# A change to a kernel

A Trainium2 kernel in raw Bass. Each change is traced through the code before it is run; then its result is given, and at the end why.

## The inputs

From the reference program:

~~~python
D_MODEL = 1024
BATCH = 1
SEQ = 256
DEPTH = 2
MIX_W = D_MODEL // 4
N_BRANCH = 4
CHUNK = 64
EPS = 1e-6
ROPE_BASE = 10000.0
CONV_K = 4
RET_HEADS = 4
RET_DK = MIX_W // RET_HEADS
RET_DV = MIX_W // RET_HEADS
SSD_HEADS = 4
SSD_P = MIX_W // SSD_HEADS
SSD_N = 128
SSD_GROUPS = 2
SSD_CONV_CH = MIX_W + 2 * SSD_GROUPS * SSD_N
GLA_HEADS = 4
GLA_DK = MIX_W // (2 * GLA_HEADS)
GLA_DV = MIX_W // GLA_HEADS
GLA_RANK = 16
GLA_TAU = 16.0
ML_HEADS = 4
ML_DK = MIX_W // ML_HEADS
ML_DV = MIX_W // ML_HEADS
D_FF = 2816
N_EXPERTS = 8
TOP_K = 2
EXPERT_FF = 2816
IN_SIZES = (
    MIX_W, MIX_W, MIX_W, MIX_W,
    MIX_W, SSD_CONV_CH, SSD_HEADS,
    GLA_HEADS * GLA_DK, GLA_HEADS * GLA_DK, MIX_W, MIX_W, GLA_RANK,
    2 * MIX_W, MIX_W, MIX_W, ML_HEADS, ML_HEADS,
    N_BRANCH * D_MODEL,
)
IN_COLS = sum(IN_SIZES)
Q_BLOCK = 128
NEG_INF = -1e30
MLA_HEADS = 8
QK_NOPE = 64
QK_ROPE = 32
V_HEAD = 64
Q_LORA = 256
KV_LORA = 128
ROPE_THETA = 10000.0
POOL_GROUPS = 4
def setup_inputs(seed=0):
    out = dict(first_inputs(seed))
    for name, value in second_inputs(seed + 1).items():
        if name != "x":
            out[name + "_2"] = value
    return out
def setup_inputs(seed=0):
    import zlib
    import numpy as np
    out = dict(_drawn_inputs(seed))
    spreads = {}
    factors = {'ret_norm_g': 4.864,
     'gla_norm_g': 2.789,
     'ml_conv_b': 3.07,
     'ml_b_i': 64.0,
     'ml_norm_g': 8.0,
     'g_cq_2': 5.71,
     'g_ckv_2': 3.471}
    for name, (base, spread) in spreads.items():
        noise = np.random.default_rng([zlib.crc32(name.encode()), seed]).standard_normal(out[name].shape)
        drawn = base * np.exp(spread * noise) if base else spread * noise
        out[name] = jnp.asarray(drawn.astype(out[name].dtype))
    for name, factor in factors.items():
        out[name] = (out[name] * factor).astype(out[name].dtype)
    return out
~~~

## The kernel

This version passes the check below. Parts that the changes do not touch are left out, as marked.

~~~python
import math
import numpy as np
from contextlib import ExitStack
import concourse.bass as bass
from concourse import mybir
F32 = mybir.dt.float32
F32R = mybir.dt.float32r
I32 = mybir.dt.int32
U32 = mybir.dt.uint32
ALU = mybir.AluOpType
ACT = mybir.ActivationFunctionType
AX = mybir.AxisListType
P = 128
STEP, LINE = 8, 16
T = 2
S = T * P
D = 1024
KD = D // P
# ... lines 19 to 21 left out
NBR = 4
FF = 2816
FC = 256
NF = FF // FC
# ... lines 26 to 28 left out
RQ, RV, RG, SZ, SX, SB, SC, SDT = 0, 512, 768, 1024, 1280, 1536, 1792, 2048
# ... lines 30 to 38 left out
NSLOT = 3
SLOTW = KD * 528
GU_W, DN_W = KD * 2 * FC, 2 * D
PIECE = 1024
NPIECE = 4
GU_PIECES, DN_PIECES = KD * 2 * FC // PIECE, 2 * D // PIECE
def pieces(c):
    return (GU_PIECES + DN_PIECES) * c - DN_PIECES * (c > 0)
ALL_PIECES = (GU_PIECES + DN_PIECES) * NF
# ... lines 48 to 50 left out
def shape_constants():
# ... lines 52 to 79 left out
    off, at, cols = 0, {}, []
    for k, v in parts.items():
        at[k] = (off, off + v.shape[1])
# ... lines 83 to 85 left out
def shape_constants2():
# ... lines 87 to 94 left out
    off, at, cols = 0, {}, []
    for k, v in parts.items():
        at[k] = (off, off + v.shape[1])
# ... lines 98 to 106 left out
CHUNKS1 = [
# ... lines 108 to 116 left out
CHUNK_PIECES = [sum(cols[1::2]) * KD // PIECE for cols, _ in CHUNKS1]
HEAD_PIECES = sum(CHUNK_PIECES[:6])
# ... lines 119 to 126 left out
BR_ORDER = (1, 3, 0, 2)
def bank_jobs1():
    jobs = [("turn", k) for k in range(4)]
    for c, (_, js) in enumerate(CHUNKS1):
        jobs += [("proj", c, j) for j in range(len(js))]
        if c == 1:
            jobs += [("ga",), ("narrow",)]
    gate = lambda b, h: [("gate", b, h, i) for i in range(T)]
    merge = lambda b, h: [("merge", b, h, i) for i in range(T)]
    jobs += gate(0, 0) + gate(0, 1)
    for b in (1, 2):
        jobs += gate(b, 0) + [("yturn", b - 1)] + gate(b, 1) + merge(b - 1, 0) + merge(b - 1, 1)
    jobs += [("yturn", 2)] + gate(3, 0) + merge(2, 0) + gate(3, 1) + merge(2, 1) + [("yturn", 3)] + merge(3, 0) + merge(3, 1)
    jobs += [("turn", 4 + k) for k in range(4)] + [("wout", h, i) for h in range(2) for i in range(T)]
    jobs += [("turn", 8 + k) for k in range(4)]
    return jobs
def bank_jobs2():
    gate = lambda b, *ns: [("gate", b, n // 2, n % 2) for n in ns]
    merge = lambda b: [("merge", b, h, i) for h in range(2) for i in range(T)]
    jobs = [("turn", k) for k in range(4)]
    for c, (_, _, js) in enumerate(CHUNKS2):
        jobs += [("proj", c, j) for j in range(len(js))]
    jobs += gate(0, 0, 1, 2, 3) + gate(1, 0, 1) + merge(0) + gate(1, 2, 3) + merge(1)
    jobs += gate(2, 0, 1) + [("yturn", 2, 0)] + gate(2, 2, 3) + merge(2)
    jobs += gate(3, 0, 1) + [("yturn", 3, 0), ("yturn", 3, 1)] + gate(3, 2, 3) + merge(3)
    jobs += [("turn", 4 + k) for k in range(4)] + [("wout", h, i) for h in range(2) for i in range(T)]
# ... lines 153 to 179 stand in the diff
        self.dve0 = dve_base + layer * n_dve
        self.end = (self.fill0 + len(jobs), self.act0 + n_act, self.dve0 + n_dve)
        self.index = {j: n for n, j in enumerate(jobs)}
    def filled(self, job):
        return self.fill0 + self.index[job] + 1
# ... lines 185 to 190 stand in the diff
    cdram = nc.inline_tensor(cvals, name="shape_constants")
    cvals2, cat2 = shape_constants2()
# ... lines 193 to 195 left out
    with ctx:
        def in_lines(stack, name, shape, dt):
            tensor = stack.enter_context(nc.sbuf_tensor(name, shape, dt))
            if -(-math.prod(shape[1:]) // STEP) * STEP % LINE:
                stack.enter_context(nc.sbuf_tensor(name + "_rest", [P, STEP], F32))
# ... lines 201 to 203 left out
        def sem(name):
            return ctx.enter_context(nc.semaphore(name))
        ring = sb("ring", [P, 2, SLOTW])
# ... lines 207 to 230 left out
        gT = sb("gT", [P, S])
        table = sb("table", [1, MAXPASS + 1], I32)
        with ExitStack() as mixers_memory:
            def mix(name, shape, dt=F32):
                return in_lines(mixers_memory, name, shape, dt)
            u_ret = mix("u_ret", [P, T, 1024])
            u_gla = mix("u_gla", [P, T, 4 + 2 * MW])
            u_ml = mix("u_ml", [P, T, ML_O + MW + 8])
            ch_in = mix("ch_in", [P, 13, S])
            conv = mix("conv", [P, 10, S])
            probs = mix("probs", [P, NH, 384])
            xdt = mix("xdt", [P, T, MW])
            y = mix("y", [P, T, MW])
            yT = mix("yT", [P, 2, 2, S])
        third_gu = sb("third_gu", [P, GU_W])
        down_w = sb("down_w", [P, NSLOT, DN_W])
        sb("down_rest", [P, 112])
# ... lines 248 to 253 stand in the diff
            return low_rows[:, k % 2, (k // 2) * S:(k // 2 + 1) * S]
        def hT_lo_pair(q):
# ... lines 256 to 259 left out
        ident, tri, ones, after = const("ident"), const("tri"), const("ones"), const("after")
# ... lines 261 to 319 left out
        probsT = ch_in[:, 4:10].rearrange("p b s -> p (b s)").rearrange("p (h n) -> p h n", h=4)
        sgu_w = ch_in[:, 10:12].rearrange("p b s -> p (b s)").rearrange("p (g j) -> p g j", g=4)
        merged_flat = merged[:].rearrange("p t d -> p (t d)")
        up_v = gates[:, 1, 0, 0:AH * VH]
        sgu_wT = scratch[:].rearrange("p (g i) -> p g i", g=4)
        pool_w = soft[:].rearrange("p t n -> p (t n)")[:, 0:P].rearrange("p (a d) -> p a d", a=2)
        poolT, sguT, attT = yT[:, 0], yT[:, 1], ch_in[:, 0:4]
        y_sgu = u_gla[:, :, 0:MW]
        y_att = u_ret[:, :, 0:512]
        mx, nmx, sums, rsum = (small[:, 88 + 8 * n:96 + 8 * n] for n in range(4))
        lat_s, lat_m, lat_r = small[:, 120:126], small[:, 126:130], small[:, 130:134]
        pb = [ctx.enter_context(nc.psum_tensor(f"pb{n}", [P, 512], F32)) for n in range(4)]
# ... lines 332 to 337 stand in the diff
        squares, xn_ready = sem("squares"), sem("xn_ready")
        half_ready, half_turned, tile_down = sem("half_ready"), sem("half_turned"), sem("tile_down")
        half_squares, narrow_in = sem("half_squares"), sem("narrow_in")
        rows_turned, perch_ready, ea_ready = sem("rows_turned"), sem("perch_ready"), sem("ea_ready")
        x_ready = sem("x_ready")
        ident_in, tables_in, first_gain_in, rstd_ready = sem("ident_in"), sem("tables_in"), sem("first_gain_in"), sem("rstd_ready")
        pre_gain_in, ffn_gain_in = sem("pre_gain_in"), [sem(f"ffn_gain_in{k}") for k in range(2)]
        conv_raw, conv_ready = sem("conv_raw"), sem("conv_ready")
        alpha_mm, sp_abs, sp_exp, soft_ready = sem("alpha_mm"), sem("sp_abs"), sem("sp_exp"), sem("soft_ready")
        cums_mm, g_ready, e_ready, xs_mm, xdt_ready = (sem(s) for s in ("cums_mm", "g_ready", "e_ready", "xs_mm", "xdt_ready"))
        wseg_ready, seg_mm, seg_exp = sem("wseg_ready"), sem("seg_mm"), sem("seg_exp")
        scores_mm, probs_ready, pv_mm, o_read, y_ready = (sem(s) for s in ("scores_mm", "probs_ready", "pv_mm", "o_read", "y_ready"))
        et_mm, mt_ready, mbc_mm, ml_arg, ml_exp, em_ready, negm_ready = (sem(s) for s in (
            "et_mm", "mt_ready", "mbc_mm", "ml_arg", "ml_exp", "em_ready", "negm_ready"))
        rot_ready, qkt_mm, qkt_ready = sem("rot_ready"), sem("qkt_mm"), sem("qkt_ready")
        gla_arg, gla_exp, gla_kq, gla_mm, gla_put = (sem(s) for s in ("gla_arg", "gla_exp", "gla_kq", "gla_mm", "gla_put"))
        merged_ready = sem("merged_ready")
        gu_mm, silu_done, h_ready, ht_mm, ht_hi, ht_ready = (sem(s) for s in (
            "gu_mm", "silu_done", "h_ready", "ht_mm", "ht_hi", "ht_ready"))
        w_hi_ready, w_split, w_used, hT_split = (sem(s) for s in ("w_hi_ready", "w_split", "w_used", "hT_split"))
        pool_split, hT_hi_ready, hT_mix_split, mT_hi_ready, up_in = (sem(s) for s in (
            "pool_split", "hT_hi_ready", "hT_mix_split", "mT_hi_ready", "up_in"))
        mask_in, pool_set = sem("mask_in"), sem("pool_set")
        e_hi_ready, e_split, e_used, xg_hi_ready = (sem(s) for s in ("e_hi_ready", "e_split", "e_used", "xg_hi_ready"))
        router_in, logits_mm, ex_arg, ex_ready = sem("router_in"), sem("logits_mm"), sem("ex_arg"), sem("ex_ready")
        both_ready, rank_mm, diag_ready, quad_mm, table_ready = (sem(s) for s in (
            "both_ready", "rank_mm", "diag_ready", "quad_mm", "table_ready"))
        sel_ready, gather_mm, xg_ready, selT_ready, scatter_mm, ys_ready = (sem(s) for s in (
            "sel_ready", "gather_mm", "xg_ready", "selT_ready", "scatter_mm", "ys_ready"))
        e_arrived = [sem(f"e_arrived{n}") for n in range(NSLOT)]
        e_silu, e_h, e_ht_mm, e_ht_hi, e_ht = (sem(s) for s in ("e_silu", "e_h", "e_ht_mm", "e_ht_hi", "e_ht"))
        zero_ready, moe_mm, sel_step = sem("zero_ready"), sem("moe_mm"), sem("sel_step")
# ... lines 370 to 374 left out
        cst2_in, sgu_in, pool_in_sem = sem("cst2_in"), sem("sgu_in"), sem("pool_in")
        lat_ready, latT_mm, latT_ready, qn_mm, qn_ready, kn_mm, kn_ready, qrv_mm, qrv_ready, q_rot_ready, qrT_mm, qrT_ready = (sem(s) for s in (
            "lat_ready", "latT_mm", "latT_ready", "qn_mm", "qn_ready", "kn_mm", "kn_ready", "qrv_mm", "qrv_ready", "q_rot_ready", "qrT_mm", "qrT_ready"))
        pooled_mm, pooled_ready, poolT_mm, poolT_ready, convT_ready = (sem(s) for s in (
            "pooled_mm", "pooled_ready", "poolT_mm", "poolT_ready", "convT_ready"))
        sgu_turned, sgu_wT_ready, vn_ready, sgu_mm, y_sgu_ready = (sem(s) for s in (
            "sgu_turned", "sgu_wT_ready", "vn_ready", "sgu_mm", "y_sgu_ready"))
        att_mm, att_max, att_exp, probsT_mm, probsT_ready, av_mm, y_att_ready = (sem(s) for s in (
            "att_mm", "att_max", "att_exp", "probsT_mm", "probsT_ready", "av_mm", "y_att_ready"))
# ... lines 384 to 390 stand in the diff
            base = BK[-1].end
        PC = Pieces()
# ... lines 393 to 411 stand in the diff
                n_used += 1
                used_at[m] = n_used
        def place_used(m):
            return (filled, closing[m]) if m in closing else (w_used, used_at[m])
        items, find, source = [], {}, {}
        uses = [0] * NSLOT
        turn_of = [0]
        def ring_slot():
            s = turn_of[0] % 2
            turn_of[0] += 1
            return s
        def add_item(key, s, loads, free):
            uses[s] += 16 * len(loads)
            find[key] = (s, uses[s])
            items.append((s, loads, free))
        def gu_slot(s):
            return ring[:, s, 0:GU_W] if s < 2 else third_gu[:]
        def by_k(w, lo, n):
            return ring_view, w[:, lo:lo + n].rearrange("(k p) n -> p k n", p=P)
        def ring_view(s, src):
            k, n = src.shape[1:]
# ... lines 433 to 440 stand in the diff
            return gu_slot(s).rearrange("p (k g n) -> p k g n", k=KD, g=2)[:, :, 1]
        def down_view(s, src):
            return down_w[:, s].rearrange("p (k n) -> p k n", k=2)
        def split_item(L, key, w, lo):
            s = ring_slot()
# ... lines 446 to 459 stand in the diff
                s = order[c % NSLOT]
                loads = []
                if c < NF:
                    loads += [(gate_view, w1[:, c * FC:(c + 1) * FC].rearrange("(k p) n -> p k n", p=P)),
# ... lines 464 to 468 left out
                last = (pieces(c + 1) if c < NF else ALL_PIECES) - 1
                add_item(("ffn", u, c), s, loads, low_done(FFN[u] + last))
                for n, (pc, q) in enumerate(PIECE_LIST):
                    if pc == c:
                        src = gu_slot(s)[:, q * PIECE:(q + 1) * PIECE] if q < GU_PIECES else (
                            down_w[:, s, (q - GU_PIECES) * PIECE:(q - GU_PIECES + 1) * PIECE])
                        source[FFN[u] + n] = (src, find[("ffn", u, c)] if n == pieces(c) else None)
        for L in range(2):
            B = BK[L]
            w_in = a["w_in"][L]
            for c, (cols, _) in enumerate(CHUNKS1):
                split_item(L, ("proj", c), w_in, cols)
                if c == 1:
                    items.append(("narrow", L))
# ... lines 483 to 496 stand in the diff
                ffn_items(0, 0, a["ffn_w1"][0], a["ffn_w3"][0], a["ffn_w2"][0])
            else:
                items.append("experts")
# ... lines 500 to 530 left out
        GAINS = [(gain[:], first_gain_in, 16, None)]
# ... lines 532 to 560 left out
        def _(sp):
            for i in range(T):
                sp.dma_start(x[:, i], a["x"][0, i * P:(i + 1) * P, :]).then_inc(x_in[i], 16)
            last = [None] * NSLOT
            for item in items:
                if item == "experts":
# ... lines 567 to 570 left out
                    last = [None] * NSLOT
# ... lines 572 to 575 left out
                if item[0] == "narrow":
                    L, at = item[1], 0
# ... lines 578 to 594 left out
                s, loads, free = item
# ... lines 596 to 605 left out
        def _(pool):
            def low_parts(lo, hi):
                for m in range(lo, hi):
                    pool.wait_ge(w_hi_ready, m + 1)
                    nc.gpsimd.tensor_tensor(w_lo[:, m % NPIECE], source[m][0], w_hi[:, m % NPIECE].bitcast(F32),
                                            ALU.subtract).then_inc(pool_split, 1)
# ... lines 612 to 632 left out
            def load_gain(n, src):
# ... lines 634 to 638 left out
                pool.dma_start(place, src.partition_broadcast(P)).then_inc(landed, 16)
            for L in range(2):
# ... lines 641 to 643 left out
                for n, name in enumerate(("ret_norm_g", "ssd_norm_g", "gla_norm_g", "ml_norm_g")):
                    pool.dma_start(ygain[:, n * MW:(n + 1) * MW], a[name][L].partition_broadcast(P)).then_inc(ygain_in, 16)
# ... lines 646 to 652 stand in the diff
            pool.wait_ge(filled, BK[1].filled(("turn", 11)))
            pool.wait_ge(xn_ready, T * 4)
# ... lines 655 to 657 left out
            for l in range(2):
# ... lines 659 to 670 left out
                pool.wait_ge(filled, BK[L].filled(("turn", 3)))
                pool.dma_start(sgu_w, a["sgu_w_2"][l].rearrange("g i j -> i g j")).then_inc(sgu_in, 16)
                low_parts(MIX[L] + 4, MIX[L] + 8)
                pool.wait_ge(filled, BK[L].filled(("proj", 3, 1)))
# ... lines 675 to 683 left out
        def _(pe):
            mm, turn = nc.tensor.matmul, nc.tensor.transpose
            def weights(key):
                s, v = find[key]
                pe.wait_ge(arrived[s], v)
                return ring[:, s]
            def open_bank(B, job):
# ... lines 691 to 697 stand in the diff
                    bank = open_bank(B, ("turn", first + k))
                    for i in range(T):
# ... lines 700 to 704 left out
                    ins.then_inc(filled, 1)
            def turn_half(L, half):
                B = BK[L]
                for k in (2 * half, 2 * half + 1):
# ... lines 709 to 714 left out
                    ins.then_inc(half_turned if half == 0 else filled, 1)
# ... lines 716 to 735 left out
            def acted(B, job):
                who, v = B.emptied(job)
                pe.wait_ge(act_emptied if who == "act" else dve_emptied, v)
            def split_product(o, a_hi, a_lo, n, cols, start, stop):
                hi, lo = w_hi[:, n % NPIECE, cols], w_lo[:, n % NPIECE, cols]
                mm(o, a_hi, hi, start=start, stop=False)
                mm(o, a_lo, hi, start=False, stop=False)
                return mm(o, a_hi, lo, start=False, stop=stop)
            def split_by_tile(L, key):
                B = BK[L]
                for i in range(T):
                    it = slice(i * P, (i + 1) * P)
# ... lines 748 to 760 left out
            def split_jobs(L, key, qs):
                B = BK[L]
                for q in qs:
# ... lines 764 to 768 left out
                    for i in range(T):
                        it = slice(i * P, (i + 1) * P)
# ... lines 771 to 779 left out
            def chunk(L, c):
                B = BK[L]
                cols, js = CHUNKS1[c]
                width, count = sum(cols[1::2]), CHUNK_PIECES[c]
                ks = KD // count
                for q in range(count):
# ... lines 786 to 790 left out
                    for bank, (kind, _, off) in zip(banks, js):
                        for kk in range(ks):
                            k, at = q * ks + kk, kk * width + off
                            for half in range(2):
                                first, last = k == 0 and half == 0, k == KD - 1 and half == 1
                                if kind == "toks":
                                    it = slice(half * P, (half + 1) * P)
# ... lines 798 to 809 left out
            def narrow(L):
# ... lines 811 to 816 left out
                ins.then_inc(filled, 1)
# ... lines 818 to 821 left out
                ins.then_inc(filled, 1)
# ... lines 823 to 832 left out
            def y_turned(L, b):
                bank = open_bank(BK[L], ("yturn", b))
                pe.wait_ge(y_ready, 4 * L + b + 1)
                for kk in range(2):
                    for i in range(T):
# ... lines 838 to 852 stand in the diff
                return mm(bank[:, S:S + P], kT[:, P:S], qT[:, P:S], start=True, stop=True)
            def weigh_values(banks, v, w=64):
# ... lines 855 to 984 left out
            def ffn(u):
                for c in range(NF + 1):
# ... lines 987 to 994 left out
                    if c == NF:
                        pe.wait_ge(ht_ready, g)
                        for i in range(T):
                            it = slice(i * P, (i + 1) * P)
# ... lines 999 to 1010 left out
                    for n, (pc, q) in enumerate(PIECE_LIST):
# ... lines 1012 to 1021 left out
                        for i in range(T):
                            it = slice(i * P, (i + 1) * P)
# ... lines 1024 to 1130 left out
            def scores2(l, g):
                for hh in range(4):
                    h = 4 * g + hh
                    for n, (i, j) in enumerate(((0, 0), (1, 0), (1, 1))):
                        o = mb[hh][:, n * P:(n + 1) * P]
                        it, jt = slice(i * P, (i + 1) * P), slice(j * P, (j + 1) * P)
# ... lines 1137 to 1299 left out
                split_by_tile(L, ("wout", 1))
# ... lines 1301 to 1310 left out
        def _(act):
# ... lines 1312 to 1327 left out
            def empty(B, job, *moves):
                act.wait_ge(filled, B.filled(job))
                for dst, src, fn, sc in moves:
                    ins = f(dst, src, fn, scale=sc)
                ins.then_inc(act_emptied, 1)
# ... lines 1333 to 1342 left out
            def proj(L, c):
# ... lines 1344 to 1346 left out
                for j, spec in enumerate(CHUNKS1[c][1]):
# ... lines 1348 to 1351 left out
                    at = {SX: 0, SB: 2, SC: 4, MQ: 6, MK: 8}
# ... lines 1353 to 1379 left out
            def high_parts(lo, hi):
                for m in range(lo, hi):
                    src, arrival = source[m]
# ... lines 1383 to 1386 left out
                    f(w_hi[:, m % NPIECE], src, ACT.Copy).then_inc(w_hi_ready, 1)
            made = [0]
            def high_to(m):
                high_parts(made[0], m)
                made[0] = m
            def hT_high(L, qs=range(4)):
                for q in qs:
                    act.wait_ge(act_emptied, BK[L].emptied(("turn", q))[1])
                    f(hT_hi[:, 2 * q:2 * q + 2], hT[:, 2 * q:2 * q + 2], ACT.Copy).then_inc(hT_hi_ready, 1)
            def merged_turned(L):
                B = BK[L]
                for q in range(4):
                    job = ("turn", 4 + q)
                    act.wait_ge(filled, B.filled(job))
                    f(hT_hi[:, 2 * q:2 * q + 2].rearrange("p k s -> p (k s)"), pb[B.index[job] % 4][:], ACT.Copy).then_inc(mT_hi_ready, 1)
            def gate(L, b, h):
                B = BK[L]
                if b >= 2:
                    act.wait_ge(dve_emptied, B.emptied(("merge", b - 2, 1, 1))[1])
                for i in range(T):
                    job = ("gate", b, h, i)
                    empty(B, job, (gates[:, b % 2, i, h * 512:(h + 1) * 512], pb[B.index[job] % 4][:], ACT.Sigmoid, 1.0))
# ... lines 1409 to 1415 stand in the diff
                proj(L, 0)
                high_to(M0 + 11)
                proj(L, 1)
# ... lines 1419 to 1466 left out
                high_to(M + 24)
                act.wait_ge(qkt_mm, L + 1)
                for n in range(2):
                    ins = f(ret_qk[:, 2 * n:2 * n + 2].rearrange("p b s -> p (b s)"), mb[2 + n][:], ACT.Copy)
# ... lines 1471 to 1494 stand in the diff
                for c in range(NF + 1):
                    g = u * NF + c
                    if c:
                        high_to(F + min(pieces(c) + 3, ALL_PIECES))
                        act.wait_ge(ht_mm, g)
                        f(fhT_hi[:].rearrange("p k s -> p (k s)"), mb[2][:], ACT.Copy).then_inc(ht_hi, 1)
# ... lines 1501 to 1512 left out
            def experts():
# ... lines 1514 to 1516 left out
                with act.Fori(0, n_pass) as t:
# ... lines 1518 to 1524 left out
                    at = 3
# ... lines 1526 to 1530 left out
                    for c in range(NF + 1):
                        if c:
                            high_parts(at, min(pieces(c) + 3, ALL_PIECES))
                            at = min(pieces(c) + 3, ALL_PIECES)
                            act.wait_ge(e_ht_mm, t * NF + c)
                            f(fhT_hi[:, :, 0:P], mb[3][:, 0:2 * P].rearrange("p (k s) -> p k s", k=2), ACT.Copy).then_inc(e_ht_hi, 1)
                        if c < NF:
                            high_parts(at, pieces(c + 1) + 1)
                            at = pieces(c + 1) + 1
# ... lines 1540 to 1563 left out
            def mixers2(l):
                L = 2 + l
                B = BK[L]
                M = MIX[L]
# ... lines 1568 to 1613 left out
                high_to(M + 26)
                gate(L, 2, 0)
                high_to(M + 28)
                act.wait_ge(probsT_mm, 8 * l + 4)
                att_exps(l, 1)
                job = ("yturn", 2, 0)
                empty(B, job, (sguT.rearrange("p k s -> p (k s)"), pb[B.index[job] % 4][:], ACT.Copy, 1.0))
                gate(L, 2, 1)
                high_to(M + 34)
                gate(L, 3, 0)
                high_to(M + 36)
                for n in range(2):
                    job = ("yturn", 3, n)
                    empty(B, job, (attT[:, 2 * n:2 * n + 2].rearrange("p k s -> p (k s)"), pb[B.index[job] % 4][:], ACT.Copy, 1.0))
# ... lines 1628 to 1631 left out
            for L in range(2):
                square_sums(2 * L, lambda i: (x_in[i], 16) if L == 0 else (x_ready, i + 1))
                for q in range(4):
                    high_to(MIX[L] + (2, 2, 3, 4)[q])
                    turned(BK[L], 0, hT, (q,))
# ... lines 1637 to 1643 stand in the diff
                    turned_early(L, hT_hi)
                    high_to(FFN[0] + NPIECE)
# ... lines 1646 to 1681 left out
        def _(v):
# ... lines 1683 to 1688 left out
            def acted(B, job):
                v.wait_ge(act_emptied, B.emptied(job)[1])
# ... lines 1691 to 1713 left out
            def gains_landed(n):
                place, landed, count, _ = GAINS[n]
# ... lines 1716 to 1784 left out
                v.wait_ge(y_ready, 4 * L + b + 1)
            def take_y(L, b):
# ... lines 1787 to 1792 stand in the diff
                    for i in range(T):
                        job = ("merge", b, h, i)
                        bank = pb[B.index[job] % 4]
# ... lines 1796 to 1798 left out
                        v.wait_ge(filled, B.filled(job))
                        if b == 0:
                            tt(m, bank[:], g, ALU.mult).then_inc(dve_emptied, 1)
                        else:
                            tt(g, bank[:], g, ALU.mult).then_inc(dve_emptied, 1)
                        v.wait_ge(dve_emptied, B.emptied(job)[1])
# ... lines 1805 to 1824 left out
            def gla_put_levels(L, rnd):
                v.wait_ge(gla_mm, 5 * L + rnd + 1)
                for h in range(NH):
# ... lines 1828 to 1831 left out
                    for s_ in range(2):
                        src = mb[h][:, s_ * S:(s_ + 1) * S].rearrange("p (a i) -> p a i", i=P)
# ... lines 1834 to 1839 left out
            def mixers(L):
# ... lines 1841 to 1852 left out
                M = M0 + HEAD_PIECES
# ... lines 1854 to 1950 left out
                for i in range(T):
                    ins = tt(y[:, i].rearrange("p (h w) -> p h w", h=NH), mb[i][:, 0:ML_O].rearrange("p (h w) -> p h w", h=NH)[:, :, 0:ML_V],
# ... lines 1953 to 1958 stand in the diff
                v.wait_ge(pv_mm, 4 * L + 2)
# ... lines 1960 to 1965 left out
                for i in range(T):
# ... lines 1967 to 1972 stand in the diff
                link(nc.vector.memset(probs[:].rearrange("p h n -> p (h n)"), 0.0))
                gla_put_levels(L, 0)
# ... lines 1975 to 1980 stand in the diff
                take_y(L, 3)
                for i in range(T):
                    ins = cp(y[:, i], mb[i][:, 0:MW])
# ... lines 1984 to 1992 stand in the diff
                              op0=ALU.mult, op1=ALU.mult)
                return ins
            def rope(dst, src, c_, s_, n):
# ... lines 1996 to 2191 left out
            def low(dst, src, hi):
                return tt(dst, src, hi.bitcast(F32), ALU.subtract)
            def low_range(lo, hi):
                for m in range(lo, hi):
                    v.wait_ge(w_hi_ready, m + 1)
                    low(w_lo[:, m % NPIECE], source[m][0], w_hi[:, m % NPIECE]).then_inc(w_split, 1)
            def low_parts(u, lo, hi):
                low_range(FFN[u] + lo, FFN[u] + hi)
# ... lines 2200 to 2214 left out
            def ffn(u):
# ... lines 2216 to 2226 left out
                at = NPIECE
                for c in range(NF + 1):
                    g = u * NF + c
                    if c:
                        low_parts(u, at, min(pieces(c) + 3, ALL_PIECES))
                        at = min(pieces(c) + 3, ALL_PIECES)
                        v.wait_ge(ht_hi, g)
                        low(fhT_lo[:].rearrange("p k s -> p (k s)"), mb[2][:], fhT_hi[:].rearrange("p k s -> p (k s)")).then_inc(ht_ready, 1)
                    if c < NF:
                        low_parts(u, at, pieces(c + 1) + 1)
                        at = pieces(c + 1) + 1
# ... lines 2238 to 2310 left out
            def experts():
# ... lines 2312 to 2314 left out
                with v.Fori(0, n_pass) as t:
# ... lines 2316 to 2321 left out
                    def low_parts(lo, hi):
                        for m in range(lo, hi):
                            c, q = PIECE_LIST[m]
                            v.wait_ge(e_hi_ready, t * ALL_PIECES + m + 1)
                            low(w_lo[:, m % NPIECE], expert_piece(c, q), w_hi[:, m % NPIECE]).then_inc(e_split, 1)
                    at = 3
# ... lines 2328 to 2340 left out
                    for c in range(NF + 1):
                        if c:
                            low_parts(at, min(pieces(c) + 3, ALL_PIECES))
                            at = min(pieces(c) + 3, ALL_PIECES)
                            v.wait_ge(e_ht_hi, t * NF + c)
                            low(fhT_lo[:, :, 0:P], mb[3][:, 0:2 * P].rearrange("p (k s) -> p k s", k=2), fhT_hi[:, :, 0:P]).then_inc(e_ht, 1)
                        if c < NF:
                            low_parts(at, pieces(c + 1) + 1)
                            at = pieces(c + 1) + 1
# ... lines 2350 to 2358 left out
                    v.wait_ge(e_used, t * ALL_PIECES + ALL_PIECES + NPIECE)
                    cp(ys[:, 512:1024], mb[1][:]).then_inc(ys_ready, 1)
                assert n[0] == 7, n[0]
                add_banks(lambda i: v.wait_ge(scatter_mm, n_pass * T + (1 + i)))
            for L in range(2):
# ... lines 2364 to 2370 stand in the diff
                    low_turned(0, 0, 0)
                    low_turned(0, 0, 1)
                    low_parts(0, 1, 2)
# ... lines 2374 to 2414 left out
~~~

## The check

Each version is built for the chip and then run in the instruction-level simulator with its race detector on. The run must end, and the outputs must be finite and agree with the reference within bounds. A version can fail by a data race, a semaphore race, a deadlock, NaN or inf, wrong values, a read of memory that it has not written, or a refusal by the build. The simulator fills memory that was never written with NaN and refuses most reads of bytes that still belong to an earlier tile.

## Change 1, to the kernel above

~~~diff
--- before.py
+++ after.py
@@ -153,27 +153,34 @@
     jobs += [("turn", 8 + k) for k in range(4)]
     return jobs
 def split_items1():
-    items = [("proj", c) for c in range(len(CHUNKS1))]
-    items += [("gate", b, h) for b in range(NBR) for h in range(2)]
-    return items + [("wout", h) for h in range(2)]
+    whole = lambda key, count=4: [(key, q) for q in range(count)]
+    items = []
+    for c, count in enumerate(CHUNK_PIECES):
+        items += whole(("proj", c), count)
+    for b, h in ((0, 0), (0, 1), (1, 0), (1, 1)):
+        items += whole(("gate", b, h))
+    items += whole(("branch", 0), 2) + whole(("gate", 2, 0)) + whole(("gate", 2, 1)) + whole(("branch", 1), 2)
+    last = whole(("gate", 3, 1))
+    items += whole(("gate", 3, 0)) + last[:2] + [(("branch", 2), 0)] + last[2:] + [(("branch", 2), 1)] + whole(("branch", 3), 2)
+    return items + whole(("wout", 0)) + whole(("wout", 1))
 def split_items2():
-    items = [("proj", 1)]
-    items += [("gate", b, h) for b in range(NBR) for h in range(2)]
-    return items + [("wout", h) for h in range(2)]
+    keys = [("proj", 1)] + [("gate", b, h) for b in range(NBR) for h in range(2)] + [("wout", h) for h in range(2)]
+    return [(key, q) for key in keys for q in range(4)]
 class Pieces:
     def __init__(self):
         self.n, self.maker, self.of = 0, [], {}
-    def add(self, key, count, maker):
-        for q in range(count):
-            self.of[key + (q,)] = self.n
-            self.maker.append(maker)
-            self.n += 1
+    def add(self, key, maker):
+        self.of[key] = self.n
+        self.maker.append(maker)
+        self.n += 1
     def nth(self, m):
         return self.maker[:m + 1].count(self.maker[m])
 class Banks:
-    def __init__(self, jobs, fill_base, act_base, dve_base, layer):
+    def __init__(self, jobs, fill_base, act_base, dve_base, layer, split_base=0):
         self.jobs = jobs
-        self.by = ["dve" if j[0] in ("merge", "wout") or (j[0] == "turn" and 4 <= j[1] < 8) else "act" for j in jobs]
+        self.by = ["dve" if j[0] in ("merge", "wout") or (j[0] == "turn" and 4 <= j[1] < 8) else (
+            "split" if j[0] == "yturn" and len(j) == 2 else "act") for j in jobs]
+        self.split0 = split_base
         n_act, n_dve = self.by.count("act"), self.by.count("dve")
         self.fill0 = fill_base + layer * len(jobs)
         self.act0 = act_base + layer * n_act
@@ -185,6 +192,8 @@
     def emptied(self, job):
         n = self.index[job]
         who = self.by[n]
+        if who == "split":
+            return who, self.split0 + job[1] + 1
         return who, (self.act0 if who == "act" else self.dve0) + self.by[:n + 1].count(who)
 def build(nc, a, out):
     cvals, cat = shape_constants()
@@ -248,6 +257,7 @@
         fhT_hi = sb("fhT_hi", [P, 2, S], F32R)
         fhT_lo = sb("fhT_lo", [P, 2, S], F32R)
         xg_lo = sb("xg_lo", [P, KD, P], F32R)
+        yT_hi, yT_lo = (xg_lo[:, 4 * n:4 * n + 4].rearrange("p (k i) s -> p k (i s)", k=2) for n in range(2))
         mrow_all = merged[:, 0, 0:2 * S].rearrange("p (k s) -> p k s", k=2)
         mrow = mrow_all[0:NH]
         def hT_lo(k):
@@ -332,6 +342,7 @@
         mb = [ctx.enter_context(nc.psum_tensor(f"mb{n}", [P, 512], F32)) for n in range(4)]
         filled, act_emptied, dve_emptied = sem("pb_filled"), sem("pb_act_emptied"), sem("pb_dve_emptied")
         arrived = [sem(f"w_arrived{n}") for n in range(NSLOT)]
+        yT_hi_ready, yT_split = sem("yT_hi_ready"), sem("yT_split")
         rows_in, params_in, x_in, gain_in, ygain_in = sem("rows_in"), sem("params_in"), [sem(f"x_in{i}") for i in range(T)], sem("gain_in"), sem("ygain_in")
         stored = sem("stored")
         dve_step = sem("dve_step")
@@ -384,7 +395,7 @@
         BK = []
         base = (0, 0, 0)
         for L in range(2):
-            BK.append(Banks(bank_jobs1(), *base, 0))
+            BK.append(Banks(bank_jobs1(), *base, 0, NBR * L))
             base = BK[-1].end
         for L in range(2):
             BK.append(Banks(bank_jobs2(), *base, 0))
@@ -393,19 +404,22 @@
         MIX, FFN = [0] * 4, [0] * 3
         for L in range(4):
             MIX[L] = PC.n
-            for key in (split_items1() if L < 2 else split_items2()):
-                head = L < 2 and key[0] == "proj" and key[1] < 6
-                PC.add((L,) + key, CHUNK_PIECES[key[1]] if head else 4, "dve" if key[0] in ("proj", "wout") and L < 2 or key[0] == "wout" else "pool")
+            for key, q in (split_items1() if L < 2 else split_items2()):
+                by_dve = key[0] == "wout" or (key[0] == "proj" and L < 2)
+                PC.add((L,) + key + (q,), "dve" if by_dve else "pool")
             if L != 1:
                 u = (0, None, 1, 2)[L]
                 FFN[u] = PC.n
-                PC.add(("ffn", u), ALL_PIECES, "dve")
+                for q in range(ALL_PIECES):
+                    PC.add(("ffn", u, q), "dve")
         def low_done(m):
             return (w_split if PC.maker[m] == "dve" else pool_split), PC.nth(m)
         closing = {}
         n_used, used_at = 0, {}
         for key, m in PC.of.items():
-            if key[0] != "ffn" and key[:-1] + (key[-1] + 1,) not in PC.of:
+            if key[1] == "branch":
+                closing[m] = BK[key[0]].filled(("merge",) + key[2:] + (T - 1,))
+            elif key[0] != "ffn" and key[:-1] + (key[-1] + 1,) not in PC.of:
                 L, job = key[0], key[1:-1]
                 closing[m] = BK[L].filled(job + (1,) if job + (1,) in BK[L].index else job + (0,))
             else:
@@ -433,8 +447,8 @@
             return ring[:, s, 0:k * n].rearrange("p (k n) -> p k n", k=k)
         def cols_view(width, at):
             return lambda s, src: ring[:, s, 0:KD * width].rearrange("p (k n) -> p k n", k=KD)[:, :, at:at + src.shape[2]]
-        def second_half_view(s, src):
-            return ring[:, s, 2 * D:4 * D].rearrange("p (k n) -> p k n", k=2)
+        def half_view(n):
+            return lambda s, src: ring[:, s, n * PIECE:(n + 1) * PIECE].rearrange("p (k n) -> p k n", k=2)
         def gate_view(s, src):
             return gu_slot(s).rearrange("p (k g n) -> p k g n", k=KD, g=2)[:, :, 0]
         def up_view(s, src):
@@ -446,14 +460,14 @@
             cols = lo if isinstance(lo, tuple) else (lo, 512)
             width = sum(cols[1::2])
             count = width * KD // PIECE
-            first = PC.of[(L,) + key + (0,)]
+            m_of = [PC.of[(L,) + key + (q,)] for q in range(count)]
             loads = []
             for n, c0 in enumerate(cols[0::2]):
                 at = sum(cols[1:2 * n:2])
                 loads.append((cols_view(width, at), w[:, c0:c0 + cols[2 * n + 1]].rearrange("(k p) n -> p k n", p=P)))
-            add_item((L,) + key, s, loads, low_done(first + count - 1))
+            add_item((L,) + key, s, loads, low_done(m_of[-1]))
             for q in range(count):
-                source[first + q] = (ring[:, s, q * PIECE:(q + 1) * PIECE], find[(L,) + key] if q == 0 else None)
+                source[m_of[q]] = (ring[:, s, q * PIECE:(q + 1) * PIECE], find[(L,) + key] if q == 0 else None)
         def ffn_items(u, L, w1, w3, w2):
             order = (turn_of[0] % 2, 1 - turn_of[0] % 2, 2)
             for c in range(NF + 1):
@@ -483,14 +497,21 @@
             def gate_items(b):
                 for h in range(2):
                     split_item(L, ("gate", b, h), w_in, GATE1 + BR_ORDER[b] * D + h * 512)
-            def branch_item(b):
-                add_item((L, "branch", b), ring_slot(), [by_k(a["w_branch"][L, BR_ORDER[b]], 0, D)],
-                         (filled, B.filled(("merge", b, 1, 1))))
+            def branch_item(*bs):
+                s = ring_slot()
+                loads = []
+                for n, b in enumerate(bs):
+                    w = a["w_branch"][L, BR_ORDER[b]]
+                    for h in range(2):
+                        loads.append((half_view(2 * n + h), w[:, h * 512:(h + 1) * 512].rearrange("(k p) n -> p k n", p=P)))
+                key = (L, "branch", bs[0])
+                add_item(key, s, loads, low_done(PC.of[(L, "branch", bs[-1], 1)]))
+                for n, b in enumerate(bs):
+                    for h in range(2):
+                        at = (2 * n + h) * PIECE
+                        source[PC.of[(L, "branch", b, h)]] = (ring[:, s, at:at + PIECE], find[key] if n == 0 and h == 0 else None)
             gate_items(0); gate_items(1); branch_item(0); gate_items(2); branch_item(1); gate_items(3)
-            s = ring_slot()
-            add_item((L, "branch", 2), s, [by_k(a["w_branch"][L, BR_ORDER[2]], 0, D), (second_half_view, a["w_branch"][L, BR_ORDER[3]].rearrange(
-                "(k p) n -> p k n", p=P))], (filled, B.filled(("merge", 3, 1, 1))))
-            find[(L, "branch", 3)] = find[(L, "branch", 2)]
+            branch_item(2, 3)
             for h in range(2):
                 split_item(L, ("wout", h), a["w_out"][L], h * 512)
             if L == 0:
@@ -646,7 +667,7 @@
                 load_gain(2 * L + 1, a["ffn_norm_g"][L])
                 pool.memset(mrow_all[:, 1], 0.0).then_inc(pool_set, 1)
                 pool.memset(u_ml[:, :, ML_V:NH * (ML_V + 1):ML_V + 1], 1.0).then_inc(pool_set, 1)
-                low_parts(MIX[L] + HEAD_PIECES + 8, MIX[L] + HEAD_PIECES + 40)
+                low_parts(MIX[L] + HEAD_PIECES + 8, MIX[L] + HEAD_PIECES + 48)
             pool.wait_ge(merged_ready, 2)
             pool.dma_start(router, a["router_w"][0].rearrange("(k p) e -> p k e", p=P)).then_inc(router_in, 16)
             load_gain(4, a["final_norm_g"])
@@ -691,7 +712,7 @@
                 n = B.index[job]
                 if n >= 4:
                     who, v = B.emptied(B.jobs[n - 4])
-                    pe.wait_ge(act_emptied if who == "act" else dve_emptied, v)
+                    pe.wait_ge({"act": act_emptied, "dve": dve_emptied, "split": yT_split}[who], v)
                 return pb[n % 4]
             def turn_jobs(B, first, src, ready):
                 for k in range(4):
@@ -838,15 +859,16 @@
                         ins = turn(bank[:, kk * S + i * P:kk * S + (i + 1) * P], y[:, i, kk * P:(kk + 1) * P], ident)
                 ins.then_inc(filled, 1)
             def merge(L, b, hs=range(2)):
-                at = 2 * D * (b == 3)
-                w = weights((L, "branch", b))[:, at:at + 2 * D].rearrange("p (k n) -> p k n", k=2)
-                acted(BK[L], ("yturn", b))
+                pe.wait_ge(yT_split, NBR * L + b + 1)
                 for h in hs:
+                    m = PC.of[(L, "branch", b, h)]
+                    pe.wait_ge(*low_done(m))
                     for i in range(T):
+                        it = slice(i * P, (i + 1) * P)
                         bank = open_bank(BK[L], ("merge", b, h, i))
                         for kk in range(2):
-                            ins = mm(bank[:], yT[:, b % 2, kk, i * P:(i + 1) * P], w[:, kk, h * 512:(h + 1) * 512],
-                                     start=kk == 0, stop=kk == 1)
+                            ins = split_product(bank[:], yT_hi[:, kk, it], yT_lo[:, kk, it], m, slice(kk * 512, (kk + 1) * 512),
+                                                kk == 0, kk == 1)
                         ins.then_inc(filled, 1)
             def score_head(bank, kT, qT):
                 mm(bank[:, 0:S], kT[:, 0:P], qT, start=True, stop=True)
@@ -1409,7 +1431,8 @@
             def yturned(L, b):
                 job = ("yturn", b)
                 B = BK[L]
-                empty(B, job, (yT[:, b % 2].rearrange("p k s -> p (k s)"), pb[B.index[job] % 4][:], ACT.Copy, 1.0))
+                act.wait_ge(filled, B.filled(job))
+                f(yT_hi.rearrange("p k s -> p (k s)"), pb[B.index[job] % 4][:], ACT.Copy).then_inc(yT_hi_ready, 1)
             def mixers(L):
                 M0, M = MIX[L], MIX[L] + HEAD_PIECES
                 high_to(M0 + 7)
@@ -1471,24 +1494,26 @@
                 ins.then_inc(qkt_ready, 1)
                 high_to(M + 24)
                 yturned(L, 0)
+                high_to(M + 26)
                 gate(L, 1, 1)
-                high_to(M + 28)
+                high_to(M + 30)
                 act.wait_ge(gla_arg, 2 * L + 1)
                 f(gla_e.rearrange("p l s -> p (l s)"), gla_e.rearrange("p l s -> p (l s)"), ACT.Exp).then_inc(gla_exp, 1)
-                high_to(M + 30)
+                high_to(M + 32)
                 gate(L, 2, 0)
-                high_to(M + 32)
+                high_to(M + 34)
                 yturned(L, 1)
+                high_to(M + 36)
                 gate(L, 2, 1)
-                high_to(M + 36)
+                high_to(M + 40)
                 act.wait_ge(gla_arg, 2 * L + 2)
                 f(gla_e.rearrange("p l s -> p (l s)"), gla_e.rearrange("p l s -> p (l s)"), ACT.Exp).then_inc(gla_exp, 1)
                 yturned(L, 2)
-                high_to(M + 38)
+                high_to(M + 42)
                 gate(L, 3, 0)
-                high_to(M + 40)
+                high_to(M + 46)
                 gate(L, 3, 1)
-                high_to(M + 44)
+                high_to(M + 50)
                 yturned(L, 3)
             def ffn(u):
                 F = FFN[u]
@@ -1637,7 +1662,7 @@
                     hT_high(L, (q,))
                 mixers(L)
                 merged_turned(L)
-                high_to(MIX[L] + HEAD_PIECES + 48)
+                high_to(MIX[L] + HEAD_PIECES + 56)
                 added = lambda i: (dve_emptied, BK[L].emptied(("wout", 1, i))[1])
                 if L == 0:
                     high_to(FFN[0] + 2)
@@ -1787,6 +1812,10 @@
                 v.wait_ge(pv_mm, 4 * L + b + 1)
                 if b:
                     v.wait_ge(filled, BK[L].filled(("yturn", b - 1)))
+            def y_low(L, b):
+                v.wait_ge(yT_hi_ready, NBR * L + b + 1)
+                low(yT_lo.rearrange("p k s -> p (k s)"), pb[BK[L].index[("yturn", b)] % 4][:],
+                    yT_hi.rearrange("p k s -> p (k s)")).then_inc(yT_split, 1)
             def merge(L, b, hs=range(2)):
                 B = BK[L]
                 for h in hs:
@@ -1953,6 +1982,7 @@
                              rden[:, 4 * i:4 * i + 4].unsqueeze(2).to_broadcast([P, NH, 64]), ALU.mult)
                 ins.then_inc(o_read, 1)
                 v.wait_ge(o_read, 4 * L + 2)
+                y_low(L, 0)
                 head_norm(L, 1, 3, u_ml[:, :, ML_O:ML_O + MW], False)
                 merge(L, 0)
                 v.wait_ge(scores_mm, 3 * L + 3)
@@ -1967,6 +1997,7 @@
                     ins = cp(y[:, i], mb[i][:, 0:MW])
                 ins.then_inc(o_read, 1)
                 v.wait_ge(o_read, 4 * L + 3)
+                y_low(L, 1)
                 head_norm(L, 2, 0, u_ret[:, :, 768:1024], False)
                 merge(L, 1)
                 v.wait_ge(pv_mm, 4 * L + 3)
@@ -1975,6 +2006,7 @@
                 gla_put_levels(L, 1)
                 gla_levels(L, 1)
                 gla_put_levels(L, 2)
+                y_low(L, 2)
                 gla_put_levels(L, 3)
                 gla_put_levels(L, 4)
                 merge(L, 2, (0,))
@@ -1984,9 +2016,11 @@
                 ins.then_inc(o_read, 1)
                 v.wait_ge(o_read, 4 * L + 4)
                 head_norm(L, 3, 2, u_gla[:, :, 4 + MW:], False)
+                y_low(L, 3)
                 merge(L, 2, (1,))
-                low_range(MIX[L] + HEAD_PIECES + 40, MIX[L] + HEAD_PIECES + 44)
+                low_range(M + 48, M + 50)
                 merge(L, 3)
+                low_range(M + 50, M + 52)
             def normed(src, n_g, cols, gcol, m, r, w):
                 for i in range(T):
                     ins = stt(out=src[:, i, cols], in0=src[:, i, cols], scalar=r[:, i:i + 1], in1=ygain[:, gcol:gcol + w],
@@ -2364,7 +2398,7 @@
                 norm(2 * L)
                 mixers(L)
                 merged_low(L)
-                low_range(MIX[L] + HEAD_PIECES + 44, MIX[L] + HEAD_PIECES + 48)
+                low_range(MIX[L] + HEAD_PIECES + 52, MIX[L] + HEAD_PIECES + 56)
                 add_out(L, 0)
                 if L == 0:
                     low_parts(0, 0, 1)
~~~

### Trace

1. Hunks in order.
 - `split_items1/2` return (key, q) pairs and `split_items1` fixes a new piece order; `Pieces.add` takes one piece.
 - `Banks` gives two-field `yturn` jobs the owner "split", valued `split0 + b + 1`.
 - `yT_hi`, `yT_lo` are views of `xg_lo`; semaphores `yT_hi_ready`, `yT_split` are new.
 - `closing` gains branch pieces; `half_view`, `m_of` and `branch_item(*bs)` change ring loads and `source`.
 - Pool's low range grows to +48; PE `open_bank` and `merge` change.
 - ACT `yturned` writes `yT_hi`, and its `high_to` targets move.
 - DVE gains `y_low` at four places, and its `wout` low ranges move.

2. Piece numbers, with M = MIX[L] + HEAD_PIECES. The old range +8 to +40 was the 32 gate pieces, so the two later proj chunks hold +0 to +7. New order: g00 8-11, g01 12-15, g10 16-19, g11 20-23, branch 0 24-25, g20 26-29, g21 30-33, branch 1 34-35, g30 36-39, g31 q0-q1 40-41, branch 2 h0 42, g31 q2-q3 43-44, branch 2 h1 45, branch 3 46-47, wout 48-55. Pool makes 8 to 47, as the maker "pool" says. DVE makes 48-49, 50-51 and 52-55. Every piece has exactly one maker, in ascending order, so `nth` agrees with the counters.

3. Does the ring hand over bytes correctly? Slots alternate: g30 A, g31 B, branch (2,3) A, wout0 B, wout1 A. Branch (2,3) enters A after `low_done` of 39, while g31 stays in B until 44. It makes four loads, half views 0 to 3, ending at 4096 elements against SLOTW 4224. Each source half is `[128,2,512]`, equal to the view. `uses` counts `16 * len(loads)`, so the arrival value is all four loads. Piece 42 carries the arrival, and 45, 46, 47 follow it on ACT. The slot's release is `low_done` of 47, the last reader. wout1 cannot overwrite early.

4. Is the piece layout what PE indexes? `half_view` puts k outer, 512 columns inner; PE takes `slice(kk * 512, (kk + 1) * 512)` with `yT_hi[:, kk, it]`. The contraction is 128 and the output 512 fp32, one bank. `start` goes only with the first product at kk = 0, and `stop` only with the last at kk = 1. The layout holds.

5. The views: `xg_lo` is `[P, 8, 128]`; four blocks become `[P, 2, 256]`, contiguous. F32R is the type `fhT_hi` also has. DVE's `low` reads one PSUM and one SBUF input, within the one-PSUM-input limit that the Trainium skill's PSUM page gives. `low` is defined before `mixers` is called. Any further alias of `xg_lo` would be in left-out lines.

6. The turned data is now single-buffered; can b overwrite b-1 while PE reads it? Job indices from gate(0,0): y0 6, g11 7-8, m0 9-12, g20 13-14, y1 15, g21 16-17, m1 18-21, y2 22, g30 23-24, m20 25-26, g31 27-28, m21 29-30, y3 31, m3 32-35. ACT writes b after `act.wait_ge(filled, B.filled(job))`, and every merge of b-1 has a smaller fill number. The Trainium skill's TensorE page says matmuls complete in program order. DVE's `yT_lo` write follows `yT_hi_ready`. PE reads after `yT_split >= 4L+b+1`, which covers ACT through DVE. The write-after-read is ordered.

7. PSUM: ACT reads the yturn bank, then DVE under `yT_hi_ready`; they do not overlap, which the skill's PSUM page requires. The next fills, m00_1 (10 after 6), m10_1 (19 after 15), m20_1 (26 after 22) and m31_1 (35 after 31), reach `open_bank`'s "split" branch. Values are 4L+1 to 4L+4, from `NBR * L`. Removed from "act", the yturn jobs also lose their ACT increment, so `act0` counts stay exact. Layer-two yturn jobs have three fields and remain "act".

8. Place reuse. Piece m reuses place m % 4 after m-4. Branch closings name `("merge", b, h, 1)`. For 42-47: 42 after 38; 43 after g30 closes; 44, 45 after g31 q0, q1; 46 after merge(2,0); 47 after g31 q2. `used_at` skips branch pieces, and `merge` does not increment `w_used`. Does g31 work with an interleaved piece? 44 takes the place of 40, so PE must finish q0 for both tiles before q3; `split_jobs(L, key, qs)` has that shape. The call itself is in left-out lines.

9. Deadlock, early part. ACT: `high_to(M + 26)` before gate(1,1) needs g11 q0, q1 used; g11's banks come from jobs 3 and 4, already emptied. `high_to(M + 30)` needs merge(0) filled; its banks come from 5, 6, 7, 8. Jobs 7 and 8 are emptied by gate(1,1) just before, job 6 by `y_low(L, 0)`. DVE reaches `y_low` after the value read for branch 1. Whether PE issues that before merge(0) lies in left-out lines; no printed line contradicts it.

10. Middle. `high_to(M + 36)` needs g21 q0, q1, whose banks follow 12 and 13: DVE merge(0) and ACT gate(2,0) did those. `high_to(M + 40)` needs merge(1) filled, banks 14 to 17, the last emptied by gate(2,1) just above. ACT's second gla exponential then waits for `gla_arg`, which DVE's `gla_levels(L, 1)` gives after its own merge(1), so delaying ACT until merge(1) is filled adds no cycle.

11. End. `high_to(M + 50)` needs 49's place, that is merge(2,1) filled. Its banks follow 25 and 26, emptied by `merge(L, 2, (0,))` before DVE blocks at `y_low(L, 3)`. Then ACT does yturned(3), DVE does y_low(3), merge(2,(1,)), lows 48-49, which ACT made. PE's merge(3) banks follow 28, 29, 30, 31, all emptied by then.

12. `low_range(M + 50, M + 52)` after `merge(L, 3)`: is ACT stuck in `merged_turned`? The four turn jobs follow banks 32-35, which DVE merge(3) empties before this wait, and they can all be filled with no further emptying. ACT copies them, then makes 50 and 51 after merge(3) is filled. DVE passes and enters `merged_low`. This rests on the merged rows being signalled inside merge(3); that line is left out. Pieces 52-55 then follow wout 0, as `low_range(... + 52, ... + 56)` expects.

13. Uses of `xg_lo` by the experts come only after layer 1's merges, whose fills DVE has waited for. `find[(L,"branch",3)]` disappears with its only printed reader.

14. Weighing: no printed line yields a fault. The riskiest new access is ACT's rewrite of single-buffered `yT_hi`, closed by `act.wait_ge(filled, B.filled(job))`. The remaining risk is a cycle through the unprinted PE order around merge(0) and merge(2). The forecast is that the version passes.

Verdict before the run: it passes the check (chance of passing: 76 in 100).

### Result

The version failed with a data race.

~~~text
RaceCondition: Single-core race (core 0)
READ(y) without proper synchronization with prior op WRITE(xg_lo) which is DVE instruction #177, but this READ is only synchronized with DVE instructions through #176.
Prior Instruction I-12658 : DVE TensorTensor wait:S[yT_hi_ready]>=1 out=[dt.float32r@xg_lo_set+512:[[1024, 128], [1, 512]]] in=[dt.float32@pb3_set:[[512, 128], [1, 512]], dt.float32@xg_lo_set:[[1024, 128], [1, 512]]] op=AluOpType.subtract  update:S[yT_split]++1
Current Instruction I-12659 : DVE TensorTensor out=[dt.float32@scratch_set:[[512, 128], [1, 512]]] in=[dt.float32@y_set:[[512, 128], [1, 512]], dt.float32@y_set:[[512, 128], [1, 512]]] op=AluOpType.mult  update:S[dve_step]++1
~~~

## Trying a fix

The message sets DVE #177, `y_low(L, 0)`, which writes `xg_lo` from element 512, against the next DVE read, of `y`. The two tensors share bytes: `xg_lo` is allocated after `mixers_memory` closes. Counted in 4-byte elements from the start of that stack, with `ML_O` likely 260, `y` spans 12080-12592 and `yT` 12592-13616. Behind `third_gu`, `down_w`, `down_rest`, `fhT_hi` and `fhT_lo`, `xg_lo` spans 11376-12400. So `yT_hi` covers the end of `probs` and part of `xdt`, and `yT_lo` covers the end of `xdt` and the front of `y`. The change's `yT_hi, yT_lo` line set this off; step 5 missed it. A wait would leave `y` overwritten. The halves need 1024 free float32r elements: the bytes of `yT`, idle in these two layers, reached by a 192-element gap after `xg_lo`.

~~~diff
--- before.py
+++ after.py
@@ -258,5 +258,7 @@
         fhT_lo = sb("fhT_lo", [P, 2, S], F32R)
         xg_lo = sb("xg_lo", [P, KD, P], F32R)
-        yT_hi, yT_lo = (xg_lo[:, 4 * n:4 * n + 4].rearrange("p (k i) s -> p k (i s)", k=2) for n in range(2))
+        sb("yT_parts_rest", [P, 192])
+        yT_parts = sb("yT_parts", [P, 2, 2, S], F32R)
+        yT_hi, yT_lo = yT_parts[:, 0], yT_parts[:, 1]
         mrow_all = merged[:, 0, 0:2 * S].rearrange("p (k s) -> p k s", k=2)
         mrow = mrow_all[0:NH]
~~~

The new tensor spans 12592-13616, exactly the bytes of `yT`, so no write of `yturned` or `y_low` touches `y`, `xdt` or `probs`. The total ends at the old peak, unless a left-out line allocates after `xg_lo`. The printed waits order reuse of both halves from one branch to the next. A left-out early use of `yT`, or a second fault in the unprinted PE order, remains possible; a pass is likelier than not. Chance of passing: 74 in 100.

The patched version passed the check.

The run confirms that moving the two halves closes the race and that the build accepts the layout; the patched version was not run on a chip. The patch cures the fault and gives up neither overlap nor part of the change. The exact ranges rest on `ML_O` = 260, and "idle in these two layers" guesses at left-out lines. A tensor made by `mix` beside `y` would also serve if the space allows.

## Why change 1 failed

The rule is one of lifetime, and it comes from the kernel's own layout: a tensor allocated after `mixers_memory` closes may share bytes with the mixers' tensors, and may be written only where those bytes hold no value still to be read. The patch keeps to this rule: `yT_parts` is used during the mixers, but on the bytes of `yT`, which the change left unused there as far as the printed lines show. Before the change no printed mixer line touched `xg_lo`, and the turned rows had their own place in `yT`.

A chip would be harmed: by the code's own layout, `y_low` overwrites part of branch 1 in `y`, and it is issued ahead of the `head_norm` that still has to read it.

The trace in hindsight. Step 5 went wrong: "Any further alias of `xg_lo` would be in left-out lines." The alias is printed: the block under `with ExitStack() as mixers_memory:` ends after `yT`, and `xg_lo` is allocated below it. The overlaps with `probs` and `xdt` were not reported.

Step 13 repeats the error. It looks for users of the name `xg_lo` (the experts) instead of users of its bytes. Step 6 orders rewrites of the two halves against PE, again by name. Step 14 then calls the rewrite of `yT_hi` the riskiest new access and finds no fault in the printed lines; the allocation lines yield one.

The neighbour of `y_low(L, 0)`, a `head_norm` reading `y`, was never set beside it.

The piece numbers, job indices and bank reuse in steps 2, 6 and 7 hold; they do not bear on the fault.

To carry over. When a change borrows an existing tensor for an earlier phase, check which allocation stack was closed before it was allocated, and compute its byte range against tensors live in that phase. A semaphore cannot repair two live values sharing bytes.
